# Reordering the last unit's products in the gate/up Strassen-Winograd schedule, with the matching ScalarE and VectorE loop edits

A Trainium2 kernel in raw Bass, reviewed for correctness before it was run.

## The reference

~~~python
import math
import jax, jax.numpy as jnp
from jax import lax
import numpy as np
D_MODEL = 1024
BATCH = 1
SEQ = 512
DEPTH = 1
HEAD_DIM = 64
MOBA_HEADS = D_MODEL // (2 * HEAD_DIM)
DIFF_HEADS = D_MODEL // (4 * HEAD_DIM)
MOBA_WIDTH = MOBA_HEADS * HEAD_DIM
DIFF_QK_WIDTH = DIFF_HEADS * 2 * HEAD_DIM
DIFF_V_DIM = 2 * HEAD_DIM
DIFF_WIDTH = DIFF_HEADS * DIFF_V_DIM
MIX_WIDTH = MOBA_WIDTH + DIFF_WIDTH
IN_PROJ_WIDTH = 3 * MOBA_WIDTH + 2 * DIFF_QK_WIDTH + DIFF_WIDTH
MOBA_BLOCK = 256
MOBA_TOPK = 3
MOBA_QCHUNK = 32
DENSE_QBLOCK = 128
FFN_HIDDEN = ((8 * D_MODEL + 3 * 256 - 1) // (3 * 256)) * 256
ROPE_THETA = 10000.0
RMS_EPS = 1e-6
kernel_name = "hymba_moba_diffattn_swiglu"
def rms_norm(x, gain):
    xf = x.astype(jnp.float32)
    xf = xf * lax.rsqrt(jnp.mean(xf * xf, axis=-1, keepdims=True) + RMS_EPS)
    return (xf * gain.astype(jnp.float32)).astype(x.dtype)
def rope_tables(seq, dim):
    inv = 1.0 / (ROPE_THETA ** (jnp.arange(0, dim, 2, dtype=jnp.float32) / dim))
    ang = jnp.arange(seq, dtype=jnp.float32)[:, None] * inv[None, :]
    ang = jnp.concatenate([ang, ang], axis=-1)
    return jnp.cos(ang), jnp.sin(ang)
def apply_rope(x, cos, sin):
    half = x.shape[-1] // 2
    rot = jnp.concatenate([-x[..., half:], x[..., :half]], axis=-1)
    return (x.astype(jnp.float32) * cos + rot.astype(jnp.float32) * sin).astype(x.dtype)
def moba_attention(q, k, v):
    B, H, S, D = q.shape
    s_pad = -(-S // MOBA_BLOCK) * MOBA_BLOCK
    pad = ((0, 0), (0, 0), (0, s_pad - S), (0, 0))
    q, k, v = jnp.pad(q, pad), jnp.pad(k, pad), jnp.pad(v, pad)
    nb = s_pad // MOBA_BLOCK
    top_k = min(MOBA_TOPK, nb)
    scale = D ** -0.5
    kb = k.reshape(B, H, nb, MOBA_BLOCK, D)
    vb = v.reshape(B, H, nb, MOBA_BLOCK, D)
    k_mean = jnp.mean(kb.astype(jnp.float32), axis=3).astype(k.dtype)
    b_ix = jnp.arange(B)[:, None, None, None]
    h_ix = jnp.arange(H)[None, :, None, None]
    C = MOBA_QCHUNK
    def chunk(c):
        start = c * C
        blk = start // MOBA_BLOCK
        qc = lax.dynamic_slice_in_dim(q, start, C, axis=2)
        gate = jnp.einsum('bhqd,bhnd->bhqn', qc, k_mean).astype(jnp.float32)
        gate = jnp.where(jnp.arange(nb) < blk, gate, -jnp.inf)
        _, sel = lax.top_k(gate, top_k)
        sel_valid = jnp.arange(top_k) < blk
        k_sel = kb[b_ix, h_ix, sel]
        v_sel = vb[b_ix, h_ix, sel]
        s_sel = jnp.einsum('bhqd,bhqrkd->bhqrk', qc, k_sel).astype(jnp.float32) * scale
        s_sel = jnp.where(sel_valid[:, None], s_sel, -jnp.inf)
        s_sel = s_sel.reshape(B, H, C, top_k * MOBA_BLOCK)
        k_own = lax.dynamic_index_in_dim(kb, blk, axis=2, keepdims=False)
        v_own = lax.dynamic_index_in_dim(vb, blk, axis=2, keepdims=False)
        s_own = jnp.einsum('bhqd,bhkd->bhqk', qc, k_own).astype(jnp.float32) * scale
        q_pos = start + jnp.arange(C)
        k_pos = blk * MOBA_BLOCK + jnp.arange(MOBA_BLOCK)
        s_own = jnp.where(k_pos[None, :] <= q_pos[:, None], s_own, -jnp.inf)
        p = jax.nn.softmax(jnp.concatenate([s_sel, s_own], axis=-1), axis=-1)
        p_sel = p[..., :top_k * MOBA_BLOCK].reshape(B, H, C, top_k, MOBA_BLOCK).astype(v.dtype)
        p_own = p[..., top_k * MOBA_BLOCK:].astype(v.dtype)
        return (jnp.einsum('bhqrk,bhqrkd->bhqd', p_sel, v_sel)
                + jnp.einsum('bhqk,bhkd->bhqd', p_own, v_own))
    outs = lax.map(chunk, jnp.arange(s_pad // C))
    out = outs.transpose(1, 2, 0, 3, 4).reshape(B, H, s_pad, D)
    return out[:, :, :S]
def diff_attention(q, k, v, lam):
    B, H, _, S, D = q.shape
    scale = D ** -0.5
    QB = DENSE_QBLOCK
    k_pos = jnp.arange(S)
    def qblock(i):
        start = i * QB
        qb = lax.dynamic_slice_in_dim(q, start, QB, axis=3)
        s = jnp.einsum('bhmqd,bhmkd->bhmqk', qb, k).astype(jnp.float32) * scale
        mask = k_pos[None, :] <= (start + jnp.arange(QB))[:, None]
        p = jax.nn.softmax(jnp.where(mask, s, -jnp.inf), axis=-1)
        a = p[:, :, 0] - lam * p[:, :, 1]
        return jnp.einsum('bhqk,bhkd->bhqd', a.astype(v.dtype), v)
    outs = lax.map(qblock, jnp.arange(S // QB))
    return outs.transpose(1, 2, 0, 3, 4).reshape(B, H, S, v.shape[-1])
def setup_inputs(seed: int = 0) -> dict:
    key = jax.random.key(seed)
    ks = jax.random.split(key, 17)
    f32 = jnp.float32
    def nrm(k, shape, scale):
        return jax.random.normal(k, shape, f32) * scale
    def gain(k, shape):
        return 1.0 + 0.02 * jax.random.normal(k, shape, f32)
    L = DEPTH
    return {
        "x": jax.random.normal(ks[0], (BATCH, SEQ, D_MODEL), f32),
        "attn_norm": gain(ks[1], (L, D_MODEL)),
        "w_in": nrm(ks[2], (L, D_MODEL, IN_PROJ_WIDTH), D_MODEL ** -0.5),
        "moba_q_norm": gain(ks[3], (L, HEAD_DIM)),
        "moba_k_norm": gain(ks[4], (L, HEAD_DIM)),
        "diff_q_norm": gain(ks[5], (L, HEAD_DIM)),
        "diff_k_norm": gain(ks[6], (L, HEAD_DIM)),
        "lambda_q1": nrm(ks[7], (L, HEAD_DIM), 0.1),
        "lambda_k1": nrm(ks[8], (L, HEAD_DIM), 0.1),
        "lambda_q2": nrm(ks[9], (L, HEAD_DIM), 0.1),
        "lambda_k2": nrm(ks[10], (L, HEAD_DIM), 0.1),
        "diff_subln": gain(ks[11], (L, DIFF_V_DIM)),
        "w_out": nrm(ks[12], (L, MIX_WIDTH, D_MODEL), MIX_WIDTH ** -0.5),
        "ffn_norm": gain(ks[13], (L, D_MODEL)),
        "w_gate": nrm(ks[14], (L, D_MODEL, FFN_HIDDEN), D_MODEL ** -0.5),
        "w_up": nrm(ks[15], (L, D_MODEL, FFN_HIDDEN), D_MODEL ** -0.5),
        "w_down": nrm(ks[16], (L, FFN_HIDDEN, D_MODEL), FFN_HIDDEN ** -0.5),
    }
def reference(x, attn_norm, w_in, moba_q_norm, moba_k_norm, diff_q_norm, diff_k_norm,
              lambda_q1, lambda_k1, lambda_q2, lambda_k2, diff_subln, w_out,
              ffn_norm, w_gate, w_up, w_down):
    B, S, _ = x.shape
    cos, sin = rope_tables(S, HEAD_DIM)
    splits = [MOBA_WIDTH, 2 * MOBA_WIDTH, 3 * MOBA_WIDTH,
              3 * MOBA_WIDTH + DIFF_QK_WIDTH, 3 * MOBA_WIDTH + 2 * DIFF_QK_WIDTH]
    for l in range(DEPTH):
        lambda_init = 0.8 - 0.6 * math.exp(-0.3 * l)
        h = rms_norm(x, attn_norm[l])
        proj = jnp.einsum('bsd,de->bse', h, w_in[l])
        mq, mk, mv, dq, dk, dv = jnp.split(proj, splits, axis=-1)
        mq = rms_norm(mq.reshape(B, S, MOBA_HEADS, HEAD_DIM), moba_q_norm[l]).transpose(0, 2, 1, 3)
        mk = rms_norm(mk.reshape(B, S, MOBA_HEADS, HEAD_DIM), moba_k_norm[l]).transpose(0, 2, 1, 3)
        mv = mv.reshape(B, S, MOBA_HEADS, HEAD_DIM).transpose(0, 2, 1, 3)
        mq, mk = apply_rope(mq, cos, sin), apply_rope(mk, cos, sin)
        moba_out = moba_attention(mq, mk, mv)
        moba_out = moba_out.transpose(0, 2, 1, 3).reshape(B, S, MOBA_WIDTH)
        dq = rms_norm(dq.reshape(B, S, DIFF_HEADS, 2, HEAD_DIM), diff_q_norm[l]).transpose(0, 2, 3, 1, 4)
        dk = rms_norm(dk.reshape(B, S, DIFF_HEADS, 2, HEAD_DIM), diff_k_norm[l]).transpose(0, 2, 3, 1, 4)
        dv = dv.reshape(B, S, DIFF_HEADS, DIFF_V_DIM).transpose(0, 2, 1, 3)
        dq, dk = apply_rope(dq, cos, sin), apply_rope(dk, cos, sin)
        lam = (jnp.exp(jnp.sum(lambda_q1[l].astype(jnp.float32) * lambda_k1[l].astype(jnp.float32)))
               - jnp.exp(jnp.sum(lambda_q2[l].astype(jnp.float32) * lambda_k2[l].astype(jnp.float32)))
               + lambda_init)
        diff_out = diff_attention(dq, dk, dv, lam)
        diff_out = rms_norm(diff_out, diff_subln[l]) * (1.0 - lambda_init)
        diff_out = diff_out.transpose(0, 2, 1, 3).reshape(B, S, DIFF_WIDTH)
        mixed = jnp.concatenate([moba_out, diff_out], axis=-1)
        x = x + jnp.einsum('bse,ed->bsd', mixed, w_out[l])
        h = rms_norm(x, ffn_norm[l])
        g = jnp.einsum('bsd,df->bsf', h, w_gate[l])
        u = jnp.einsum('bsd,df->bsf', h, w_up[l])
        x = x + jnp.einsum('bsf,fd->bsd', jax.nn.silu(g) * u, w_down[l])
    return x
_drawn_inputs = setup_inputs
def setup_inputs(seed=0):
    import zlib
    import numpy as np
    out = dict(_drawn_inputs(seed))
    spreads = {}
    factors = {'attn_norm': 2.757,
     'moba_q_norm': 8.0,
     'moba_k_norm': 8.0,
     'diff_q_norm': 4.857,
     'diff_k_norm': 4.754,
     'lambda_k1': 2.926,
     'lambda_q2': 7.528,
     'lambda_k2': 8.0,
     'diff_subln': 4.741,
     'ffn_norm': 4.152}
    for name, (base, spread) in spreads.items():
        noise = np.random.default_rng([zlib.crc32(name.encode()), seed]).standard_normal(out[name].shape)
        drawn = base * np.exp(spread * noise) if base else spread * noise
        out[name] = __import__('jax').numpy.asarray(drawn.astype(out[name].dtype))
    for name, factor in factors.items():
        out[name] = (out[name] * factor).astype(out[name].dtype)
    return out
~~~

## The kernel before

This version passed the check below.

Parts that the change does not touch are left out, as marked.

~~~python
from contextlib import ExitStack
import concourse.bass as bass
from concourse import mybir
ALU = mybir.AluOpType
ACT = mybir.ActivationFunctionType
AX = mybir.AxisListType
F32 = mybir.dt.float32
F32R = mybir.dt.float32r
U32 = mybir.dt.uint32
P = 128
SEQ = 512
D = 1024
FFN = 2816
HEAD = 64
EPS = 1e-6
BLOCK = 256
TT = SEQ // P
KT = D // P
PAIRS = 8
MOBA_PAIRS = 4
FT = FFN // P
LAMBDA_INIT = 0.8 - 0.6 * 1.0
Q_GAIN, K_GAIN = KT, KT + PAIRS
RSQRT_OPS = 9
CUBIC = 3.0 / 8.0
RSQRT_MAGIC = 0x5F3759DF
MASKED = -(2.0 ** 127)
MS_ROWS = 97
WARM = 9
IDLE = 2
VISITS = ((0, 1), (2,), (3,))
NV = len(VISITS)
FIRST_HALF, SECOND_HALF = slice(0, D // 2), slice(D // 2, D)
def score_at(qt):
    return 2 * P if qt == 0 else 0
OUT_BANKS = ((0, 1, 7, 2), (4, 5, 6, 3))
G_OUT = 3 * PAIRS
G_FFN = G_OUT + KT
G_DOWN = G_FFN + 2 * FT
TILES = G_DOWN + FT
UNITS = FT // 2
HALF = SEQ // 2
KTH = KT // 2
SLOTS = 4
assert FT % 2 == 0
assert SEQ // BLOCK == 2, "MoBA is causal attention for two blocks only"
RING3 = G_OUT + 3
LOADS_BEFORE = (RING3 // 3 + 1, RING3 // 3 + 1, RING3 // 3 + 1, 2)
assert RING3 % 4 == 3
def gate_order():
    order = [(role, 0) for role in ROLES]
    for u in range(1, UNITS):
        order += [("Q1", u)] + [("Q4", u - 1)] * (u > 1) + [("Q2", u)] + [("Q3", u - 1)] * (u > 1)
        order += [("Q6", u), ("Q5", u), ("Q7", u)]
    return order + [("Q4", UNITS - 1), ("Q3", UNITS - 1)]
ROLES = ("B11", "B21", "B12", "B22")
ORDER = gate_order()
PLACE = {q: n for n, q in enumerate(ORDER)}
PRODUCTS = len(ORDER)
AGAIN = SLOTS
FIRST = ((4, 0, 0), (4, 1, 1), (5, 0, 2), (5, 1, 3), (2, 0, 0), (2, 1, 1), (3, 0, 2), (3, 1, 3))
SUM_ORDER = [(u, n) for u in range(1, UNITS) for n in (1, 2, 3, 4)]
SUM_AT = {s: n + 1 for n, s in enumerate(SUM_ORDER)}
def done(n):
    return n + AGAIN + 1
DOWN = ("P1", "P2", "P5", "P6", "P3", "P7", "P4")
CHUNKS = (UNITS + 1) // 2
STEPS = len(DOWN) * CHUNKS
HOMES = {("B11", c): c for c in range(CHUNKS)} | {("B21", c): 6 + c for c in range(CHUNKS)} | {
    ("B22", c): (12, 13, 6, 7, 8, 9)[c] for c in range(CHUNKS)}
SUM_HALF = UNITS // 2 + 1
def step_at(q, c):
    return DOWN.index(q) * CHUNKS + c
def chunk_pairs(c):
    return min(2, UNITS - 2 * c)
def tenant(home, role):
    return 1 + (role == "B22" and home in (6, 7, 8, 9))
def build(nc, x, wt, vec, gain2, lams, ident_in, mask_in, cos_in, sin_in, out):
    with ExitStack() as ctx:
        cursor = [16512]
        def place(name, shape, dt, at=None):
            n = 4
            for s in shape[1:]:
                n *= s
            if at is None:
                at = cursor[0]
                cursor[0] += n
            return nc.alloc_sbuf_tensor_at(name, shape, dt, offset=at), at
        def sem(name):
            return ctx.enter_context(nc.semaphore(name))
        X, _ = place("residual", [P, TT, D], F32)
        RAW, _ = place("w_raw", [P, 4, D], F32)
        WH, at_wh = place("w_hi", [P, 4, D], F32R)
        WL, at_wl = place("w_lo", [P, 4, D], F32R)
        ident, _ = place("ident", [P, P], F32)
        mask, _ = place("mask", [P, P], F32)
        cosT, at_cos = place("cos", [P, SEQ], F32)
        sinT, _ = place("sin", [P, SEQ], F32)
        small, _ = place("small", [P, 256], F32)
        QG, at_tmp = place("q_gained", [P, SEQ], F32)
        QR, _ = place("q_rotated", [P, SEQ], F32)
        QS, _ = place("q_roped", [P, SEQ], F32)
        KG, _ = place("k_gained", [P, SEQ], F32)
        KR, _ = place("k_rotated", [P, SEQ], F32)
        KS, _ = place("k_roped", [P, SEQ], F32)
        VT, _ = place("v_by_dim", [P, SEQ], F32)
        C1, _ = place("q1_kept", [P, SEQ], F32, at_tmp)
        V3, _ = place("q167_kept", [P, SEQ], F32, at_tmp + 2048)
        V2A, _ = place("q16_kept_0", [P, SEQ], F32, at_tmp + 2 * 2048)
        G0, _ = place("gate_first", [P, SEQ], F32, at_tmp + 3 * 2048)
        T1, _ = place("w_sum_1", [P, D], F32, at_tmp + 4 * 2048)
        U1, _ = place("up_second", [P, SEQ], F32, at_tmp + 6 * 2048)
        WO, _ = place("w_out_parts", [P, 2, D], F32R, at_tmp)
        KB = 1024
        SHIFT = 320
        H1, r0 = place("h_parts", [P, KT, 2, SEQ], F32R)
        MIX, r1 = place("mixed_parts", [P, KT, 2, SEQ], F32R)
        SC, _ = place("h2_sum_parts", [P, 5, 2, KTH, HALF], F32R, r0 + SHIFT)
        LATE = [place(f"down_raw_{n}", [P, D], F32, r0 + (4 * n if n < 5 else 34) * KB)[0] for n in range(6)]
        SN, _ = place("hidden_sums", [P, UNITS, HALF], F32, r0 + 22 * KB)
# ... lines 121 to 124 left out
        HID, _ = place("hidden", [P, FT, SEQ], F32, r0 + 62 * KB + SHIFT)
        A1, _ = place("h2_first_parts", [P, 2, KT, HALF], F32R, r0 + 106 * KB + SHIFT)
        AR, _ = place("hidden_parts", [P, SLOTS, 2, SEQ], F32R, r0 + 106 * KB + 512)
# ... lines 128 to 130 left out
        VF, _ = place("v_turned", [P, TT, P], F32, r2)
        QF, _ = place("q_ready", [P, SEQ], F32, r2 + 8 * KB)
        KF, _ = place("k_ready", [P, SEQ], F32, r2 + 10 * KB)
        SQQ, _ = place("q_squared", [P, SEQ], F32, r2 + 16 * KB)
        SQK, _ = place("k_squared", [P, SEQ], F32, r2 + 18 * KB)
        MSR, _ = place("mean_square_rows", [P, 2, HALF], F32, r2 + 2 * KB)
        KBC, _ = place("k_rstd_spread", [P, TT, 2, HEAD], F32, r2 + 20 * KB)
        ON, _ = place("o_normed", [P, TT, P], F32, r2 + 22 * KB)
# ... lines 139 to 144 left out
        SR, _ = place("h2_sums", [P, 4, KTH, HALF], F32, r2 + 2 * KB + SHIFT)
        PT, _ = place("probsT", [P, 2, TT, SEQ], F32, r3)
        JUNK, _ = place("squares", [P, 2, D], F32, r3 + 16 * KB)
        PR0, _ = place("probs_0", [P, 2, SEQ], F32, at_wh + 3 * 4 * D)
        PR1, _ = place("probs_1", [P, 2, SEQ], F32, at_wl + 3 * 4 * D)
        PR = (PR0, PR1)
        VEC = small[:, 0:28]
        IND = small[:, 26:28]
        NA = small[:, 32:48]
        NY = small[:, 64:80]
        NZ = small[:, 80:96]
        RQ = small[:, 96:104]
        SUM = small[:, 104:112]
        RS = small[:, 112:120]
        MX = small[:, 120:128]
        NB = small[:, 128:136]
        SS = small[:, 136:140]
        SO = small[:, 140:144]
        LP = small[:, 144:148]
        MLAM = small[:, 148:149]
        SUBG = small[:, 149:150]
        NL = small[:, 152:156]
        S2 = small[:, 156:160]
        EX = small[:, 160:176]
        EO = small[:, 176:180]
        XR = small[:, 180:184]
        ps = ctx.enter_context(nc.psum_tensor("ps", [P, 8, SEQ], F32))
# ... lines 172 to 193 left out
        g0_s, u1_s, u0_s = sem("gate_first_sum"), sem("up_second_sum"), sem("up_first_sum")
        sg0_s, sg1_s = sem("silu_first"), sem("silu_second")
        hid_s = sem("hidden_half")
        w_hi = sem("w_hi_ready")
# ... lines 198 to 261 left out
        def from_(t, n):
            return not isinstance(t, int) or t >= n
        def turned(t, qt, a, moba):
            if moba:
                return t * 8 + (2 * qt + a + 1)
            return t * 4 + (4 * MOBA_PAIRS + qt + 1)
        def turned_at(qt, moba):
            return 3 * P if moba and qt == 0 else 0
        def maps(moba):
            return range(2) if moba else range(1)
# ... lines 272 to 286 left out
        def down_raw_wait(engine, role, c):
            home = HOMES[role, c]
            odd = UNITS // 2
            before = 0 if home >= 8 else odd if home < 4 else LOADS_BEFORE[home % 4] + UNITS - odd
            engine.wait_ge(down_raw_sem(role, c), 16 * (before + tenant(home, role)))
        def down_rows(role, c):
# ... lines 293 to 311 left out
        def product_source(n):
            q, u = ORDER[n]
            if u == 0:
                return unit_raw(u, q)
            if q == "Q5":
                return T1[:]
            if q == "Q6":
                return T2[:]
            return unit_raw(u, {"Q1": "B11", "Q2": "B21", "Q7": "B12", "Q4": "B21", "Q3": "B22"}[q])
        def bank(q, u):
            if q in ("Q1", "Q6", "Q7", "Q4"):
                return (4, 6)[u % 2]
            return {"Q2": 5, "Q5": 7, "Q3": 7}[q]
        block = ctx.enter_context(nc.Block())
        @block.sync
        def _(sp):
# ... lines 328 to 364 left out
            def unit_load(u, role):
# ... lines 366 to 370 left out
                else:
                    last = {"B11": "Q1", "B21": "Q4", "B12": "Q7", "B22": "Q3"}[role] if u > 2 else role
                    sp.wait_ge(c_lo, PLACE[last, u - 2] + 1)
                    if role == "B11" and u > 2:
                        sp.wait_ge(sums_w, SUM_AT[u - 2, 1])
                g = G_FFN + 4 * u + (role in ("B12", "B22"))
# ... lines 377 to 380 left out
            def down_load(role, c):
# ... lines 382 to 384 left out
                elif home < 8:
                    u = UNITS - 2 + home // 4
                    last = ("Q1", "Q4", "Q7", "Q3")[home % 4]
                    sp.wait_ge(c_lo, PLACE[last, u] + 1)
                    if home % 4 == 0:
# ... lines 390 to 392 left out
                sp.dma_start(down_raw(role, c).rearrange("p (f n) -> p f n", n=SEQ),
                             down_rows(role, c)).then_inc(down_raw_sem(role, c), 16)
            for u in range(UNITS):
                for role in ROLES:
                    unit_load(u, role)
# ... lines 398 to 426 left out
        def _(act):
# ... lines 428 to 430 left out
            def project_hi(p, j):
                if from_(p, 1) or j >= 3:
                    act.wait_ge(w_used, p * 3 + (j - 2))
                split_hi(j % 3, p + (j // 3 + 1))
# ... lines 435 to 446 left out
            def product_hi(n):
# ... lines 448 to 452 left out
                if u == 0:
                    unit_raw_wait(act, u, q)
                elif q in ("Q1", "Q2", "Q3"):
                    unit_raw_wait(act, u, {"Q1": "B11", "Q2": "B21", "Q3": "B22"}[q])
                else:
                    act.wait_ge(sums_w, SUM_AT[u, {"Q5": 1, "Q6": 2, "Q7": 3, "Q4": 4}[q]])
                nc.scalar.activation(WH[:, n % SLOTS], product_source(n), ACT.Copy).then_inc(c_hi, 1)
            def evacuate(p, j, bank, SQ, G, ev, col, evs, o_used):
# ... lines 461 to 484 left out
            def exps(t, v, moba):
                act.wait_ge(nb_s, t * NV + (v + 1))
                for qt in VISITS[v]:
                    W = (qt + 1) * P
# ... lines 489 to 652 left out
            def keep_q1(u):
                act.wait_ge(c_used, done(PLACE["Q1", u]))
                if u >= 2:
                    act.wait_ge(g0_s, u - 1)
                nc.scalar.activation(C1[:], ps[:, bank("Q1", u)], ACT.Copy).then_inc(c1_s, 1)
            def keep_q16(u):
                act.wait_ge(c_used, done(PLACE["Q6", u]))
                if u >= 3:
                    act.wait_ge(u0_s, u - 2)
                nc.scalar.activation(V2[u % 2][:], ps[:, bank("Q6", u)], ACT.Copy).then_inc(v2_s, 1)
            def keep_q167(u):
                act.wait_ge(c_used, done(PLACE["Q7", u]))
                if u >= 2:
                    act.wait_ge(u1_s, u - 1)
                nc.scalar.activation(V3[:], ps[:, bank("Q7", u)], ACT.Copy).then_inc(v3_s, 1)
            def silu_whole(n, G, sg):
                act.wait_ge(c_used, n)
                nc.scalar.activation(G[:], ps[:, FIRST[n - 1][0]], ACT.Silu).then_inc(sg, 1)
            def silu_first(u):
                act.wait_ge(g0_s, u)
                nc.scalar.activation(G0[:], G0[:], ACT.Silu).then_inc(sg0_s, 1)
            def silu_second(u):
                act.wait_ge(c_used, done(PLACE["Q4", u]))
                act.wait_ge(hid_s, 2 * u if u == 1 else 2 * u - 1)
                nc.scalar.activation(G1[:], ps[:, bank("Q4", u)], ACT.Silu).then_inc(sg1_s, 1)
            def down_hi(s):
                n, q, c = PRODUCTS + s, DOWN[s // CHUNKS], s % CHUNKS
# ... lines 680 to 685 left out
                    act.wait_ge(t3_added[c], 16)
                nc.scalar.activation(WH[:, n % SLOTS, 0:chunk_pairs(c) * SEQ], down_source(q, c),
                                     ACT.Copy).then_inc(c_hi, 1)
            def hidden_hi(s):
                q, c = DOWN[s // CHUNKS], s % CHUNKS
                part = 1 if 2 * c + chunk_pairs(c) <= SUM_HALF else 2
                if s < SLOTS:
                    act.wait_ge(c_used, done(PLACE["Q2", UNITS - 1]))
                else:
                    act.wait_ge(c_used, done(PRODUCTS + s - SLOTS))
                if q in ("P1", "P2"):
                    act.wait_ge(hid_s, 2 * (2 * c + chunk_pairs(c)))
                if q == "P5":
                    act.wait_ge(s1_s, part)
                if q == "P6":
                    act.wait_ge(s2_s_, part)
                if q == "P3":
                    act.wait_ge(s4_s, part)
                if q == "P7":
                    act.wait_ge(s3_s, part)
                nc.scalar.activation(hidden_part(s, 0), hidden_source(q, c), ACT.Copy).then_inc(ah_s, 1)
            for tt in range(TT):
                act.wait_ge(res, TT + tt + 1)
                if tt >= 1:
                    act.wait_ge(s2_s, tt)
                nc.scalar.activation(JUNK2[:], X[:, tt], ACT.Square, accum_out=S2[:, tt:tt + 1]).then_inc(s2_s, 1)
                if tt >= 1:
                    h2_raw(tt - 1)
                    if tt - 1 < 2:
                        first_hi(tt - 1)
            second_hi(2)
            h2_raw(TT - 1)
            second_hi(3)
            sum_hi(0, SR[:, 1], ss2_s, 2)
            sum_hi(1, SR[:, 0], sa_s, 2)
            silu_whole(2, G0, sg0_s)
            product_hi(4)
            sum_hi(2, SR[:, 2], ss3_s, 1)
            product_hi(5)
            silu_whole(6, G1, sg1_s)
            product_hi(6)
            act.wait_ge(c_used, 7)
            sum_hi(3, SR[:, 3], ss4_s, 1)
            product_hi(7)
            for n, (q, u) in enumerate(ORDER):
                if u == 0:
                    continue
                if q == "Q1":
                    keep_q1(u)
                if q == "Q6":
                    keep_q16(u)
                if q == "Q7":
                    keep_q167(u)
                if q == "Q4":
                    silu_second(u)
                if (q, u) == ("Q2", 1):
                    silu_first(1)
                if q == "Q3" and u + 1 < UNITS:
                    silu_first(u + 1)
                if n + SLOTS < PRODUCTS:
                    product_hi(n + SLOTS)
                else:
                    down_hi(n + SLOTS - PRODUCTS)
                    hidden_hi(n + SLOTS - PRODUCTS)
            for s in range(SLOTS, STEPS):
                down_hi(s)
                hidden_hi(s)
        @block.vector
        def _(dve):
            def step(ins, chain, n):
                ins.then_inc(chain, 1)
                dve.wait_ge(chain, n)
            def rsqrt(src, n, scale, chain, turn, eps=None):
                a, y, z = (v[:, 0:n] for v in (NA, NY, NZ))
                at = turn * RSQRT_OPS
                if eps is None:
                    step(nc.vector.tensor_scalar(a, src, scale, EPS, ALU.mult, ALU.add), chain, at + 1)
                else:
                    step(nc.vector.scalar_tensor_tensor(out=a, in0=src, scalar=scale, in1=eps, op0=ALU.mult,
                                                        op1=ALU.add), chain, at + 1)
                step(nc.vector.tensor_scalar(y.bitcast(U32), a.bitcast(U32), -0.5, float(RSQRT_MAGIC),
                                             ALU.mult, ALU.add), chain, at + 2)
                step(nc.vector.tensor_tensor(z, y, y, ALU.mult), chain, at + 3)
                step(nc.vector.scalar_tensor_tensor(out=z, in0=z, scalar=-0.5 * CUBIC, in1=a, op0=ALU.mult,
                                                    op1=ALU.mult), chain, at + 4)
                step(nc.vector.scalar_tensor_tensor(out=y, in0=z, scalar=1.5 * CUBIC, in1=y, op0=ALU.add,
                                                    op1=ALU.mult), chain, at + 5)
                step(nc.vector.scalar_tensor_tensor(out=z, in0=y, scalar=1.0 / CUBIC ** 2, in1=y, op0=ALU.mult,
                                                    op1=ALU.mult), chain, at + 6)
                step(nc.vector.tensor_tensor(z, z, a, ALU.mult), chain, at + 7)
                step(nc.vector.scalar_tensor_tensor(out=z, in0=z, scalar=-10.0 / 3.0, in1=z, op0=ALU.add,
                                                    op1=ALU.mult), chain, at + 8)
                step(nc.vector.scalar_tensor_tensor(out=y, in0=z, scalar=5.0, in1=y, op0=ALU.add, op1=ALU.mult),
                     chain, at + 9)
                return y
            def split_lo(slot, n):
                dve.wait_ge(w_hi, n)
                nc.vector.tensor_tensor(WL[:, slot], RAW[:, slot], WH[:, slot].bitcast(F32),
                                        ALU.subtract).then_inc(w_lo, 1)
            def project_lo(p, j):
                split_lo(j % 3, p * 3 + (j + 1))
            def out_lo(g):
                dve.wait_ge(w_hi, g + 1)
                if g == RING3:
                    nc.vector.tensor_tensor(WO[:, 1], RAW[:, 3], WO[:, 0].bitcast(F32), ALU.subtract).then_inc(w_lo, 1)
                else:
                    k = 2 * (g - RING3 - 1)
                    nc.vector.tensor_tensor(H1[:, k:k + 2, 1], RAW[:, g % 4].rearrange("p (k n) -> p k n", k=2),
                                            H1[:, k:k + 2, 0].bitcast(F32), ALU.subtract).then_inc(w_lo, 1)
            def product_lo(n):
                dve.wait_ge(c_hi, n + 1)
                nc.vector.tensor_tensor(WL[:, n % SLOTS], product_source(n), WH[:, n % SLOTS].bitcast(F32),
                                        ALU.subtract).then_inc(c_lo, 1)
# ... lines 799 to 866 left out
            def norm(t, v, moba):
# ... lines 868 to 877 left out
                for qt in VISITS[v]:
                    W = (qt + 1) * P
# ... lines 880 to 884 left out
                    else:
                        nc.vector.scalar_tensor_tensor(out=p0, in0=p1, scalar=NL[:, qt:qt + 1], in1=p0, op0=ALU.mult,
                                                       op1=ALU.add).then_inc(pn_s, 1)
                if not moba and v == NV - 1:
                    sums = SUM.rearrange("p (t a) -> p t a", a=2)[:, :, 0]
                    nc.vector.scalar_tensor_tensor(out=EO, in0=sums, scalar=EPS, in1=sums, op0=ALU.mult,
# ... lines 891 to 1069 left out
            def sum_3():
                dve.wait_ge(ss2_s, 2)
                nc.vector.tensor_tensor(SR[:, 3], H2R[:, KTH:KT, 0:HALF], SR[:, 1], ALU.add).then_inc(ss4_s, 1)
            def w_sum(u, n):
                b11, b21, b12, b22 = (unit_raw(u, role) for role in ROLES)
                if n == 1:
                    if u >= 2:
                        dve.wait_ge(c_lo, PLACE["Q5", u - 1] + 1)
                    unit_raw_wait(dve, u, "B11")
                    unit_raw_wait(dve, u, "B12")
                    nc.vector.tensor_tensor(T1[:], b11, b12, ALU.add).then_inc(sums_w, 1)
                if n == 2:
                    if u >= 2:
                        dve.wait_ge(c_lo, PLACE["Q6", u - 1] + 1)
                    unit_raw_wait(dve, u, "B22")
                    dve.wait_ge(sums_w, SUM_AT[u, 1])
# ... lines 1086 to 1089 left out
                if n == 4:
                    unit_raw_wait(dve, u, "B21")
                    dve.wait_ge(c_lo, PLACE["Q2", u] + 1)
                    dve.wait_ge(sums_w, SUM_AT[u, 3])
                    nc.vector.tensor_tensor(b21, T2[:], b21, ALU.add).then_inc(sums_w, 1)
            def sum_lo(i, source):
                dve.wait_ge(sc_hi, i + 1)
                nc.vector.tensor_tensor(SC[:, i, 1], source, SC[:, i, 0].bitcast(F32), ALU.subtract).then_inc(sc_lo, 1)
            def gate_first(u):
                dve.wait_ge(c1_s, u)
                dve.wait_ge(c_used, done(PLACE["Q2", u]))
                dve.wait_ge(hid_s, 2 * u)
                nc.vector.tensor_tensor(G0[:], ps[:, bank("Q2", u)], C1[:], ALU.add).then_inc(g0_s, 1)
            def up_second(u):
                dve.wait_ge(v3_s, u)
                dve.wait_ge(c_used, done(PLACE["Q5", u]))
                if u >= 2:
                    dve.wait_ge(hid_s, 2 * u - 1)
                nc.vector.tensor_tensor(U1[:], ps[:, bank("Q5", u)], V3[:], ALU.subtract).then_inc(u1_s, 1)
            def hidden_second(u):
                dve.wait_ge(sg1_s, u + 1)
# ... lines 1111 to 1113 left out
            def up_and_hidden_first(u):
                dve.wait_ge(v2_s, u)
                dve.wait_ge(c_used, done(PLACE["Q3", u]))
                nc.vector.tensor_tensor(U0[:], ps[:, bank("Q3", u)], V2[u % 2][:], ALU.subtract).then_inc(u0_s, 1)
                dve.wait_ge(sg0_s, u + 1)
                dve.wait_ge(u0_s, u)
# ... lines 1120 to 1137 left out
            def part_pairs(part):
                return (0, SUM_HALF) if part == 1 else (SUM_HALF, UNITS - SUM_HALF)
            def hidden_sum_1(part):
                first, count = part_pairs(part)
# ... lines 1142 to 1151 left out
                first, count = part_pairs(part)
                dve.wait_ge(al_s, step_at("P5", (first + count - 1) // 2) + 1)
                nc.vector.tensor_tensor(SN[:, first:first + count], SN[:, first:first + count],
                                        hidden_block(0, 0, first, count), ALU.subtract).then_inc(s2_s_, 1)
            def hidden_sum_4(part):
                first, count = part_pairs(part)
                dve.wait_ge(al_s, step_at("P6", (first + count - 1) // 2) + 1)
                nc.vector.tensor_tensor(SN[:, first:first + count], SN[:, first:first + count],
                                        hidden_block(1, 0, first, count), ALU.add).then_inc(s4_s, 1)
            def fold(q, tokens, half, banks, op, added):
                dve.wait_ge(c_used, done(PRODUCTS + step_at(q, CHUNKS - 1)))
                at = (slice(None), slice(2 * tokens, 2 * tokens + 2), slice(half * SEQ, (half + 1) * SEQ))
                if op == ALU.add:
                    nc.vector.tensor_tensor(X[at], X[at], ps[:, banks:banks + 2], ALU.add).then_inc(added, 1)
                else:
                    nc.vector.tensor_tensor(X[at], X[at], ps[:, banks:banks + 2], ALU.subtract).then_inc(added, 1)
            product_lo(0)
            product_lo(1)
            for tt in range(TT):
                add_residual(0, tt)
            product_lo(2)
            product_lo(3)
            dve.wait_ge(gain2_in, 16)
            for tt in range(TT):
                add_residual(1, tt)
                if tt == 2:
                    first_lo(0)
                dve.wait_ge(s2_s, tt + 1)
                y = rsqrt(S2[:, tt:tt + 1], 1, 1.0 / D, h2_newton, tt)
                if tt == 2:
                    first_lo(1)
                nc.vector.scalar_tensor_tensor(out=HN2[:, tt], in0=X[:, tt], scalar=y, in1=G2[:], op0=ALU.mult,
                                               op1=ALU.mult).then_inc(hn, 1)
            sums(2)
            second_lo(2)
            sums(3)
            second_lo(3)
            sum_lo(0, SR[:, 1])
            sum_2()
            sum_lo(1, SR[:, 0])
            sum_3()
            w_sum(1, 1)
            hidden_whole(4, G0, sg0_s, slice(0, HALF))
            w_sum(1, 2)
            product_lo(4)
            sum_lo(2, SR[:, 2])
            w_sum(1, 3)
            product_lo(5)
            product_lo(6)
            sum_lo(3, SR[:, 3])
            product_lo(7)
            hidden_whole(8, G1, sg1_s, slice(HALF, SEQ))
            for n, (q, u) in enumerate(ORDER):
                if u == 0:
                    continue
                if q == "Q7":
                    up_second(u)
                if q == "Q4":
                    hidden_second(u)
                if q == "Q3":
                    up_and_hidden_first(u)
                    if u + 1 < UNITS:
                        gate_first(u + 1)
                if (q, u) == ("Q2", 1):
                    gate_first(1)
                if n + SLOTS < PRODUCTS:
                    product_lo(n + SLOTS)
                else:
                    down_lo(n + SLOTS - PRODUCTS)
                    hidden_lo(n + SLOTS - PRODUCTS)
                if q == "Q1" and u >= 2:
                    w_sum(u, 3)
                if q == "Q2":
                    w_sum(u, 4)
                if u < UNITS - 1 and q in ("Q6", "Q5"):
                    w_sum(u + 1, {"Q6": 1, "Q5": 2}[q])
            for s in range(SLOTS, STEPS):
                down_lo(s)
                hidden_lo(s)
                if s == step_at("P2", 2):
                    hidden_sum_1(1)
                if s == step_at("P2", 3):
                    fold("P1", 0, 0, 0, ALU.add, x11a_s)
                if s == step_at("P2", 4):
                    hidden_sum_1(2)
                if s == step_at("P2", 5):
                    hidden_sum_3(1)
                if s == step_at("P5", 1):
                    hidden_sum_3(2)
                if s == step_at("P5", 2):
                    hidden_sum_2(1)
                if s == step_at("P5", 3):
                    dve.wait_ge(x11a_s, 1)
                    fold("P2", 0, 0, 2, ALU.add, y_add)
                if s == step_at("P5", 5):
                    hidden_sum_2(2)
                if s == step_at("P6", 2):
                    hidden_sum_4(1)
                if s == step_at("P6", 3):
                    fold("P5", 1, 1, 4, ALU.add, x22a_s)
                if s == step_at("P6", 5):
                    hidden_sum_4(2)
                if s == step_at("P3", 3):
                    fold("P6", 0, 1, 0, ALU.subtract, x12a_s)
                if s == step_at("P7", 3):
                    dve.wait_ge(x12a_s, 1)
                    fold("P3", 0, 1, 4, ALU.add, y_add)
                if s == step_at("P4", 3):
                    dve.wait_ge(x22a_s, 1)
                    fold("P7", 1, 1, 0, ALU.subtract, y_add)
                    fold("P7", 1, 0, 0, ALU.add, x21a_s)
            dve.wait_ge(x21a_s, 1)
            for t in range(2):
                dve.wait_ge(y_done, t + 1)
                at = (slice(None), 2 + t, slice(0, SEQ))
                nc.vector.tensor_tensor(X[at], ps[:, 6 + t], X[at], ALU.add).then_inc(y_add, 1)
        @block.tensor
        def _(pe):
            def product(dst, lh, ll, rh, rl, start, stop):
                nc.tensor.matmul(dst, lh, rh, start=start, stop=False, skip_group_check=True)
                nc.tensor.matmul(dst, lh, rl, start=False, stop=False, skip_group_check=True)
                return nc.tensor.matmul(dst, ll, rh, start=False, stop=stop, skip_group_check=True)
            def project(p, n):
                j, k = divmod(n, KT)
                early = not from_(p, 1) and j < 2
                if early and k == 0:
                    pe.wait_ge(half_hi, j + 1)
                    pe.wait_ge(half_lo, j + 1)
# ... lines 1280 to 1282 left out
                if k == 0:
                    if j == 0 and from_(p, 1):
                        pe.wait_ge(v_ev, p)
                    if j == 1 and from_(p, 1):
                        pe.wait_ge(k_ev, p * 2)
                    if j == 2:
                        pe.wait_ge(q_ev, p * 2 + 2)
                if j == 0 and not from_(p, 1):
                    pe.wait_ge(hh, k + 1)
                    pe.wait_ge(hl, k + 1)
# ... lines 1293 to 1331 left out
            def scores(t, v):
                first = VISITS[v][0]
                if v == 0:
                    pe.wait_ge(q_step, t * 3 + 3)
                    pe.wait_ge(kn_s, t + 1)
                if from_(t, 1) or v >= 1:
                    pe.wait_ge(ex_s, t * 8 + 2 * first)
                rows = (slice(0, HEAD), slice(HEAD, P))
                for qt in VISITS[v]:
                    W = (qt + 1) * P
# ... lines 1342 to 1346 left out
            def turn_p(t, qt, moba, squares_of=None):
                for a in maps(moba):
                    n = turned(t, qt, a, moba)
                    pe.wait_ge(pn_s, n)
                    if moba and qt == 1:
                        if from_(t, 1):
                            pe.wait_ge(pt_ev, n - 4)
                    elif from_(t, 1) or qt >= 1:
                        pe.wait_ge(pt_ev, n - 2)
                    bank, at = 4 + (a if moba else qt % 2), turned_at(qt, moba)
                    for kt in range(qt + 1):
                        if squares_of is not None and (a, kt) == (maps(moba)[-1], qt):
                            squares_ready(squares_of)
                        ins = nc.tensor.transpose(ps[:, bank, at + kt * P:at + (kt + 1) * P],
# ... lines 1361 to 1588 left out
            def first_product(i):
# ... lines 1590 to 1596 left out
                for f in range(2):
# ... lines 1598 to 1601 left out
                    for k in range(KTH):
# ... lines 1603 to 1607 left out
                        ins = product(ps[:, bank, f * HALF:(f + 1) * HALF], WH[:, slot, w], WL[:, slot, w], rh, rl,
                                      half == 0 and f == 0 and k == 0, k == KTH - 1)
                ins.then_inc(c_used, 1)
            def gate_product(n):
                q, u = ORDER[n]
                if u == 1 and q in ("Q6", "Q5", "Q7", "Q3"):
                    pe.wait_ge(sc_lo, {"Q6": 1, "Q5": 2, "Q7": 3, "Q3": 4}[q])
                if q == "Q1":
                    if u == 1:
                        pe.wait_ge(res, TT + 3)
                    else:
                        pe.wait_ge(sg1_s, u - 1)
                if q == "Q2":
                    if u == 1:
                        pe.wait_ge(hid_s, 1)
                    else:
                        pe.wait_ge(g0_s, u - 1)
                if q == "Q6":
                    pe.wait_ge(c1_s, u)
                if q == "Q7":
                    pe.wait_ge(v2_s, u)
                if q == "Q4":
                    pe.wait_ge(v3_s, u)
                if q == "Q5" and u >= 2:
                    pe.wait_ge(u0_s, u - 1)
                if q == "Q3":
                    pe.wait_ge(u1_s, u)
                pe.wait_ge(c_lo, n + 1)
                for f in range(2):
                    for k in range(KTH):
                        w = slice((f * KTH + k) * P, (f * KTH + k + 1) * P)
                        if q in ("Q1", "Q2"):
                            kk = k + KTH * (q == "Q2")
                            rh, rl = A1[:, 0, kk], A1[:, 1, kk]
                        else:
                            i = ("Q6", "Q5", "Q7", "Q3", "Q4").index(q)
                            rh, rl = SC[:, i, 0, k], SC[:, i, 1, k]
                        ins = product(ps[:, bank(q, u), f * HALF:(f + 1) * HALF], WH[:, n % SLOTS, w],
                                      WL[:, n % SLOTS, w], rh, rl,
                                      q in ("Q1", "Q2", "Q5") and f == 0 and k == 0, k == KTH - 1)
                ins.then_inc(c_used, 1)
            def down(s, pair, t):
# ... lines 1650 to 1652 left out
                qs, cs = slice(pair * HALF + t * P, pair * HALF + (t + 1) * P), slice(pair * SEQ, (pair + 1) * SEQ)
                begin = q in ("P1", "P2", "P5", "P4") and c == 0 and pair == 0
                return product(ps[:, bank + t], AR[:, s % SLOTS, 0, qs], AR[:, s % SLOTS, 1, qs],
                               WH[:, n, cs], WL[:, n, cs], begin, c == CHUNKS - 1 and pair == chunk_pairs(c) - 1)
            def down_ready(s):
                pe.wait_ge(c_lo, PRODUCTS + s + 1)
# ... lines 1659 to 1663 left out
            TAIL = 2
            for s in range(STEPS - TAIL):
                down_ready(s)
                if s == step_at("P5", 0):
                    pe.wait_ge(sg1_s, UNITS)
                    pe.wait_ge(u0_s, UNITS - 1)
                if s == step_at("P6", 0):
                    pe.wait_ge(x11a_s, 1)
# ... lines 1672 to 1686 left out
def kernel(**inputs):
# ... lines 1688 to 1709 left out
    for p in range(PAIRS):
        kind = "moba" if p < MOBA_PAIRS else "diff"
        vec[:, 8 + p] = _np.tile(a[kind + "_q_norm"][0], 2)
        vec[:, 16 + p] = _np.tile(a[kind + "_k_norm"][0], 2)
# ... lines 1714 to 1717 left out
    cos = _np.tile(_np.cos(ang), (4, 1)).astype(f32)
    sin = _np.tile(_np.concatenate([-_np.sin(ang), _np.sin(ang)]), (2, 1)).astype(f32)
# ... lines 1720 to 1734 left out
    args = [nc.dram_tensor(n, v.shape, _mybir.dt.from_np(v.dtype), kind="ExternalInput").ap() for n, v in arrays.items()]
    out = nc.dram_tensor("out", (TT, P, D), _mybir.dt.float32, kind="ExternalOutput").ap()
# ... lines 1737 to 1740 left out
~~~

## The change

The change gives the last gate/up unit its own product order: Q6 and Q7 come forward and Q2 moves back, next to Q5. The last unit's first gate half, its SiLU, the up half and weight sums 3 and 4 are moved to the loop positions that match. All other units keep their schedule. The aim is to shorten dependent waits on the way from the gate/up products into the down projection.

~~~diff
--- before.py
+++ after.py
@@ -38,8 +38,9 @@
 G_FFN = G_OUT + KT
 G_DOWN = G_FFN + 2 * FT
 TILES = G_DOWN + FT
 UNITS = FT // 2
+LAST = UNITS - 1
 HALF = SEQ // 2
 KTH = KT // 2
 SLOTS = 4
 assert FT % 2 == 0
@@ -48,12 +49,14 @@
 LOADS_BEFORE = (RING3 // 3 + 1, RING3 // 3 + 1, RING3 // 3 + 1, 2)
 assert RING3 % 4 == 3
 def gate_order():
     order = [(role, 0) for role in ROLES]
-    for u in range(1, UNITS):
+    for u in range(1, LAST):
         order += [("Q1", u)] + [("Q4", u - 1)] * (u > 1) + [("Q2", u)] + [("Q3", u - 1)] * (u > 1)
         order += [("Q6", u), ("Q5", u), ("Q7", u)]
-    return order + [("Q4", UNITS - 1), ("Q3", UNITS - 1)]
+    u = LAST
+    order += [("Q1", u), ("Q4", u - 1), ("Q6", u), ("Q3", u - 1), ("Q7", u), ("Q2", u), ("Q5", u)]
+    return order + [("Q4", u), ("Q3", u)]
 ROLES = ("B11", "B21", "B12", "B22")
 ORDER = gate_order()
 PLACE = {q: n for n, q in enumerate(ORDER)}
 PRODUCTS = len(ORDER)
@@ -737,11 +740,11 @@
                 if q == "Q7":
                     keep_q167(u)
                 if q == "Q4":
                     silu_second(u)
-                if (q, u) == ("Q2", 1):
-                    silu_first(1)
-                if q == "Q3" and u + 1 < UNITS:
+                if q == "Q2" and u in (1, LAST):
+                    silu_first(u)
+                if q == "Q3" and u + 1 < LAST:
                     silu_first(u + 1)
                 if n + SLOTS < PRODUCTS:
                     product_hi(n + SLOTS)
                 else:
@@ -1203,26 +1206,28 @@
             hidden_whole(8, G1, sg1_s, slice(HALF, SEQ))
             for n, (q, u) in enumerate(ORDER):
                 if u == 0:
                     continue
-                if q == "Q7":
+                if (q == "Q7" and u < LAST) or (q == "Q5" and u == LAST):
                     up_second(u)
                 if q == "Q4":
                     hidden_second(u)
                 if q == "Q3":
                     up_and_hidden_first(u)
-                    if u + 1 < UNITS:
+                    if u + 1 < LAST:
                         gate_first(u + 1)
-                if (q, u) == ("Q2", 1):
-                    gate_first(1)
+                if q == "Q2" and u in (1, LAST):
+                    gate_first(u)
                 if n + SLOTS < PRODUCTS:
                     product_lo(n + SLOTS)
                 else:
                     down_lo(n + SLOTS - PRODUCTS)
                     hidden_lo(n + SLOTS - PRODUCTS)
-                if q == "Q1" and u >= 2:
+                if q == "Q1" and 2 <= u < LAST:
                     w_sum(u, 3)
-                if q == "Q2":
+                if q == "Q7" and u + 1 == LAST:
+                    w_sum(LAST, 3)
+                if (q == "Q2" and u < LAST) or (q == "Q6" and u == LAST):
                     w_sum(u, 4)
                 if u < UNITS - 1 and q in ("Q6", "Q5"):
                     w_sum(u + 1, {"Q6": 1, "Q5": 2}[q])
             for s in range(SLOTS, STEPS):
~~~

## The check

The check is the build for the chip, then a run in the instruction-level simulator with its race detector on. The run must end, and the outputs must be finite and agree with the reference within bounds. The ways it can end:

A. it passes
B. a data race: two accesses to the same memory (SBUF, PSUM or DRAM) that nothing orders, a PSUM bank conflict among them
C. a semaphore race: a wait that different increments can meet, or an increment or clear that is not ordered with a wait and can change what the wait sees
D. deadlock or hang: instructions wait on each other for ever, whether the build finds the cycle, the simulator stops, or the run times out
E. NaN or inf turns up in an output or on the way
F. wrong values: finite, but they differ from the reference by more than the check allows
G. a read of memory that was never written or still holds another tile's data, or an access out of bounds
H. the build refuses the kernel: no space, an operand or instruction that the hardware rules do not allow, or a check of the builder such as low-precision accumulation
I. the chip stops the program with an error

## The review, before the run

**Order, with numbers.** `UNITS` is 11 and `LAST` is 10. Unit 0 takes places 0–3 and unit 1 takes 4–8. For units 2 to 9, Q1(u) is at 9+7(u−2).
- Unit 9: Q1 58, Q4(8) 59, Q2 60, Q3(8) 61, Q6 62, Q5 63, Q7 64.
- New tail: Q1(10) 65, Q4(9) 66, Q6(10) 67, Q3(9) 68, Q7(10) 69, Q2(10) 70, Q5(10) 71, Q4(10) 72, Q3(10) 73.
- `PRODUCTS` stays 74. The first index that differs is 67, which was Q2(10).

**Weight sums against the split pipeline (highest risk).** At iteration n, ScalarE runs `product_hi(n + SLOTS)` and VectorE runs `product_lo(n + SLOTS)`. VectorE issues `w_sum` only after that. `product_lo` starts with `dve.wait_ge(c_hi, n + 1)`. For Q4 to Q7, `product_hi` starts with a wait on `sums_w`. A sum hung on iteration m can therefore feed only products at m+5 or later.

Sums for unit 10:
- Sum 1 at Q6(9)=62 feeds Q5(10)=71. Safe.
- Sum 3 at Q7(9)=64 (moved) feeds Q7(10)=69. Distance 5, safe.
- Sum 4 at Q6(10)=67 (moved) feeds Q4(10)=72. Distance 5, safe. Its own wait for Q2's low part needs `c_lo` 71, and `product_lo(71)` has already brought it to 72.
- Sum 2 is still at Q5(9)=63, through the unchanged `w_sum(u + 1, {"Q6": 1, "Q5": 2}[q])`. It feeds Q6(10), now at 67. Distance 4, not safe.

At iteration 63:
- ScalarE enters `product_hi(67)` and waits `sums_w >= SUM_AT[10, 2]` = 9·4+2 = 38.
- VectorE has issued 36 sums for units 1–9 plus (10,1), so `sums_w` is 37.
- VectorE enters `product_lo(67)` and waits `c_hi >= 68`. Only `product_hi(67)` can supply that count.
- `w_sum(10, 2)`, the 38th increment, comes later in VectorE's program order.

Each engine waits on the other. TensorE then stops in `gate_product(67)` at `c_lo >= 68`, and the down loads and output behind it never finish. In the old order Q6(10) was at 69, distance 6, so the same placement worked.

Could the cycle open? The Trainium skill's PSUM page says the ScalarE and VectorE queues are strict FIFO, so the sum cannot overtake the wait. In the shown code only `w_sum` increments `sums_w`, in `SUM_ORDER`. The omitted head of `product_hi` can only add waits.

**Sum counts.** Execution order is (9,4), (10,1), (10,2), (10,3), (10,4), with nothing doubled or dropped. This matches `SUM_ORDER`.

**PSUM banks.** Bank 4 runs Q1, Q6, Q7, Q4 of unit 10, with start only on Q1. Bank 7 runs Q5(9), Q3(9), Q5(10), Q3(10), and Q5(10) waits `u0_s >= 9`. Q2(10) in bank 5 waits `g0_s >= 9`. Safe.

**Evacuation.**
- `up_second(10)` moves to Q5 and needs `hid_s` 19, reached after `hidden_second(9)` at 66.
- `gate_first(10)` moves to Q2 and needs `hid_s` 20, reached at Q3(9)=68.
- `silu_first(10)` waits `g0_s >= 10`, which VectorE supplies in the same iteration.
- `keep_q167(10)` needs `u1_s` 9, from Q7(9).

None of these makes a cycle of its own.

**A1 and AR share bytes.** `hidden_hi` waits `done(PLACE["Q2", UNITS - 1])`, which follows the new place, so the last reader of A1 still gates the overwrite.

**DMA reuse of raw weights.** `unit_load` looks only at places of unit 8 and below, which are unchanged. The down loads that overwrite the raw weights of units 9 and 10 take their `c_lo` thresholds from `PLACE`.

**Numerics, shapes, dtypes.** No operand, sign or region changes. Up to product 66 the instruction streams match the passing version, so no race or bad value is expected earlier.

**Least trusted place:** sum 2 of the last unit, still behind `product_lo` at Q5(9). Running it at Q6(9), right after sum 1, would restore distance 5.

Chances: A 3%, B 1%, C 1%, D 93%, E 0.5%, F 0.5%, G 0.5%, H 0.5%, I 0%.

Forecast: D

## The result

The version deadlocked.

~~~text
DeadlockException: Deadlock detected!
simulate(): machine quiescent with 7 timeline(s) still parked — deadlock:
  core 0 I-1289: parked on SemWait { wait: SyncWait { sync_type: semaphore, id: 122, ant_name: Some("w_sums_ready"), wait_mode: sem_ge_imm, wait_value: Some(38), wait_reg: None }, receive_overhead_ns: 8 }
  core 0 I-1291: parked on DeviceAcquire { device: Engine { engine: Activation, component: WAIT_STAGE }, role: OTHER, parts: DeviceParts { mask: 65535, mode: 0 } }
  core 0 I-2899: parked on SemWait { wait: SyncWait { sync_type: semaphore, id: 123, ant_name: Some("product_hi_ready"), wait_mode: sem_ge_imm, wait_value: Some(68), wait_reg: None }, receive_overhead_ns: 7 }
  core 0 I-2902: parked on DeviceAcquire { device: Engine { engine: DVE, component: WAIT_STAGE }, role: OTHER, parts: DeviceParts { mask: 65535, mode: 0 } }
  core 0 I-308: parked on SemWait { wait: SyncWait { sync_type: semaphore, id: 124, ant_name: Some("product_lo_ready"), wait_mode: sem_ge_imm, wait_value: Some(69), wait_reg: None }, receive_overhead_ns: 0 }
  core 0 I-358: parked on SemWait { wait: SyncWait { sync_type: semaphore, id: 124, ant_name: Some("product_lo_ready"), wait_mode: sem_ge_imm, wait_value: Some(75), wait_reg: None }, receive_overhead_ns: 8 }
  core 0 I-6318: parked on SemWait { wait: SyncWait { sync_type: semaphore, id: 140, ant_name: Some("q167_kept"), wait_mode: sem_ge_imm, wait_value: Some(9), wait_reg: None }, receive_overhead_ns: 12 }
  Core 0: ACT waits for DVE, DVE waits for ACT.
  The program has branches, so an instruction said to be still to come may never run.
  Core 0: ACT is stuck at I-1289 (Activation, kernel.py:462): w_sums_ready (Sem122) is 37 and must be >= 38. DVE I-2903 (TensorTensor, kernel.py:1089) would add 1, but comes 2 instructions after I-2899, where DVE is stuck; 2 more instructions would add to it.
  Core 0: DVE is stuck at I-2899 (TensorTensor, kernel.py:800): product_hi_ready (Sem123) is 67 and must be >= 68. ACT I-1289 (Activation, kernel.py:462) would add 1, but ACT is stuck at it; 48 more instructions would add to it.
  Core 0: PL is stuck at I-358 (DMACopy, kernel.py:417): product_lo_ready (Sem124) is 67 and must be >= 75. DVE I-2899 (TensorTensor, kernel.py:800) would add 1, but DVE is stuck at it; 48 more instructions would add to it.
  Core 0: PE is stuck at I-6318 (EventSemaphore, just before kernel.py:1276): q167_kept (Sem140) is 8 and must be >= 9. ACT I-1292 (Activation, kernel.py:670) would add 1, but comes 2 instructions after I-1289, where ACT is stuck; 1 more instruction would add to it.
[cut]
~~~

## The repair

A later version passed the same check. Against the failing version:

~~~diff
--- before.py
+++ after.py
@@ -47,21 +47,20 @@
 assert SEQ // BLOCK == 2, "MoBA is causal attention for two blocks only"
 RING3 = G_OUT + 3
 LOADS_BEFORE = (RING3 // 3 + 1, RING3 // 3 + 1, RING3 // 3 + 1, 2)
 assert RING3 % 4 == 3
 def gate_order():
     order = [(role, 0) for role in ROLES]
     for u in range(1, LAST):
         order += [("Q1", u)] + [("Q4", u - 1)] * (u > 1) + [("Q2", u)] + [("Q3", u - 1)] * (u > 1)
         order += [("Q6", u), ("Q5", u), ("Q7", u)]
-    u = LAST
-    order += [("Q1", u), ("Q4", u - 1), ("Q6", u), ("Q3", u - 1), ("Q7", u), ("Q2", u), ("Q5", u)]
-    return order + [("Q4", u), ("Q3", u)]
+    order += [("Q1", LAST), ("Q4", LAST - 1), ("Q2", LAST), ("Q6", LAST), ("Q3", LAST - 1), ("Q7", LAST)]
+    return order + [("Q5", LAST), ("Q4", LAST), ("Q3", LAST)]
 ROLES = ("B11", "B21", "B12", "B22")
 ORDER = gate_order()
 PLACE = {q: n for n, q in enumerate(ORDER)}
 PRODUCTS = len(ORDER)
 AGAIN = SLOTS
 FIRST = ((4, 0, 0), (4, 1, 1), (5, 0, 2), (5, 1, 3), (2, 0, 0), (2, 1, 1), (3, 0, 2), (3, 1, 3))
 SUM_ORDER = [(u, n) for u in range(1, UNITS) for n in (1, 2, 3, 4)]
 SUM_AT = {s: n + 1 for n, s in enumerate(SUM_ORDER)}
 def done(n):
@@ -735,21 +734,21 @@
                     continue
                 if q == "Q1":
                     keep_q1(u)
                 if q == "Q6":
                     keep_q16(u)
                 if q == "Q7":
                     keep_q167(u)
                 if q == "Q4":
                     silu_second(u)
-                if q == "Q2" and u in (1, LAST):
-                    silu_first(u)
-                if q == "Q3" and u + 1 < LAST:
+                if (q, u) == ("Q2", 1):
+                    silu_first(1)
+                if q == "Q3" and u + 1 < UNITS:
                     silu_first(u + 1)
                 if n + SLOTS < PRODUCTS:
                     product_hi(n + SLOTS)
                 else:
                     down_hi(n + SLOTS - PRODUCTS)
                     hidden_hi(n + SLOTS - PRODUCTS)
             for s in range(SLOTS, STEPS):
                 down_hi(s)
                 hidden_hi(s)
@@ -1201,38 +1200,36 @@
             w_sum(1, 3)
             product_lo(5)
             product_lo(6)
             sum_lo(3, SR[:, 3])
             product_lo(7)
             hidden_whole(8, G1, sg1_s, slice(HALF, SEQ))
             for n, (q, u) in enumerate(ORDER):
                 if u == 0:
                     continue
-                if (q == "Q7" and u < LAST) or (q == "Q5" and u == LAST):
+                if q == ("Q5" if u == LAST else "Q7"):
                     up_second(u)
                 if q == "Q4":
                     hidden_second(u)
                 if q == "Q3":
                     up_and_hidden_first(u)
-                    if u + 1 < LAST:
+                    if u + 1 < UNITS:
                         gate_first(u + 1)
-                if q == "Q2" and u in (1, LAST):
-                    gate_first(u)
+                if (q, u) == ("Q2", 1):
+                    gate_first(1)
                 if n + SLOTS < PRODUCTS:
                     product_lo(n + SLOTS)
                 else:
                     down_lo(n + SLOTS - PRODUCTS)
                     hidden_lo(n + SLOTS - PRODUCTS)
-                if q == "Q1" and 2 <= u < LAST:
+                if q == "Q1" and u >= 2:
                     w_sum(u, 3)
-                if q == "Q7" and u + 1 == LAST:
-                    w_sum(LAST, 3)
-                if (q == "Q2" and u < LAST) or (q == "Q6" and u == LAST):
+                if q == "Q2":
                     w_sum(u, 4)
                 if u < UNITS - 1 and q in ("Q6", "Q5"):
                     w_sum(u + 1, {"Q6": 1, "Q5": 2}[q])
             for s in range(SLOTS, STEPS):
                 down_lo(s)
                 hidden_lo(s)
                 if s == step_at("P2", 2):
                     hidden_sum_1(1)
                 if s == step_at("P2", 3):
~~~

## Which parts matter

Each of these was run through the same check:

- the repair without its part at lines 1210 to 1210 (from `if (q == "Q7" and u < LAST) or (q == "Q5" and u == LAST):`) of the failing version: passed the check
- only the part of the repair at lines 56 to 58 (from `u = LAST`) of the failing version: deadlocked, as before
- only the part of the repair at lines 744 to 746 (from `if q == "Q2" and u in (1, LAST):`) of the failing version: deadlocked, as before
- only the part of the repair at lines 1210 to 1210 (from `if (q == "Q7" and u < LAST) or (q == "Q5" and u == LAST):`) of the failing version: deadlocked, as before
- only the part of the repair at lines 1216 to 1219 (from `if u + 1 < LAST:`) of the failing version: deadlocked, as before
- only the part of the repair at lines 1225 to 1229 (from `if q == "Q1" and 2 <= u < LAST:`) of the failing version: deadlocked, as before

## Why

**The fault.** The new tail in `gate_order()` moved the last unit's Q6 forward. The weight sum that feeds it stayed where it was.

With `UNITS` = 11, `LAST` is 10. Unit 0 fills places 0–3 and unit 1 places 4–8. Q1(u) of units 2 to 9 stands at 9+7(u−2). So Q6(9), Q5(9) and Q7(9) are at 62, 63 and 64. The failing tail gives Q1(10) 65, Q4(9) 66, Q6(10) 67.

Sum 2 of unit 10 comes from the unchanged line `w_sum(u + 1, {"Q6": 1, "Q5": 2}[q])` at iteration 63. Both loops work `SLOTS` = 4 products ahead, so iteration 63 also handles product 67.

In code order at iteration 63:
- ScalarE runs `product_hi(67)`, which waits `sums_w >= SUM_AT[10, 2]` = 9·4+2 = 38.
- VectorE runs `product_lo(67)`, which waits `c_hi >= 68`. Only after that does it reach `w_sum(10, 2)`.

VectorE has issued 36 sums for units 1–9 plus sum 1 of unit 10, which makes 37. The 38th stands behind a wait that only `product_hi(67)` can satisfy. The message agrees: `w_sums_ready (Sem122) is 37 and must be >= 38`, `product_hi_ready (Sem123) is 67 and must be >= 68`, and the missing increment is DVE's, 2 instructions after its stuck one.

The other parked engines follow. TensorE waits for `q167_kept` 9, which in `gate_product` is Q4(9), product 66. ScalarE supplies it with `keep_q167(9)` at iteration 64, behind its own stall. The waits for `product_lo_ready` 69 and 75 cannot be met while it stands at 67.

**What the repair does.** It leaves sum 2 in place and puts Q2(10) at 67 and Q6(10) at 68. Q2's source is raw B21, which needs no sum. Q6 is now five places after iteration 63, so VectorE reaches sum 2 without first waiting for ScalarE's `product_hi(68)`, which needs it. That removes the cycle itself; it does not merely quiet the check.

The order part alone still deadlocked. By the code, the failing version's other edits do not fit the new order:
- `gate_first(10)` at Q2 (67) waits `hid_s` 20, while `up_and_hidden_first(9)` comes later on VectorE, at Q3(9) = 69. This takes each of the two hidden steps to add one; their increments are in omitted lines, but the other `hid_s` waits fit.
- Sum 4 at Q6(10) = 68 feeds Q4(10) = 72, again a distance of four.
- `silu_first(10)` at Q2 would precede the moved `gate_first(10)`: ScalarE would wait for a step that VectorE reaches only after `product_lo(71)`, whose high part ScalarE has not issued.

So the edits to `silu_first`, `gate_first` and sum 4 go with the order. Each deadlocked alone (sum 4's together with sum 3's), as it must, because none touches place 67 or sum 2. Sum 3 also moves, from Q7(9) = 64 to Q1(10) = 65. With Q7(10) now at 70 both placements clear distance five, so that move looks optional (not run).

The `up_second` edit at line 1210 has nothing to do with the fault. Both conditions select the same trips, and the repair passed without it.

**Not settled.** The messages of the partial runs are not printed, so the reasons above for the order-only deadlock rest on the code. Keeping the failing order and running `w_sum(LAST, 2)` at Q6(9), after sum 1, would restore distance five. That is not run, and part of `w_sum` is omitted.

## On a chip

It would hang on a chip as well, since the increment that ScalarE and VectorE each owe the other stands behind that engine's own unsatisfied wait. This rests on the code's order and on the Trainium skill's PSUM page, which calls the ScalarE and VectorE queues strict FIFO; no chip run is shown.

## The review in hindsight

The review was right in letter and cause. The deciding step was to number the new order, then set each weight sum's iteration against the product it feeds, with five places as the minimum because `product_lo` runs before `w_sum` in the same iteration. That gave "Distance 4, not safe" for sum 2, and the predicted values 37 against 38 and `c_hi` 68 are those in the message.

One detail was wrong: "TensorE then stops in `gate_product(67)` at `c_lo >= 68`". TensorE stopped one product earlier, at Q4(9), on `pe.wait_ge(v3_s, u)`. The shown ScalarE loop reveals it: `keep_q167(9)` belongs to iteration 64, after the stalled `product_hi(67)`. The review assumed product 66 would run without checking its evacuation wait.

The proposed remedy, sum 2 at Q6(9), was not run; the repair moved Q6 instead.

## What to carry to other kernels

When a software-pipelined order is changed, renumber it and compare, for every producer tied to a loop position, its iteration plus the lookahead with the place of its consumer. If the producer is issued after the lookahead work of its iteration, and that work waits for the consumer of the same place, the consumer must be at least lookahead plus one places later. Check the producers whose lines did not change too, since here the sum that came too late for the new order was issued by an untouched line. Recheck every companion edit against the final order: here the corrected order alone still deadlocked.
